# A change to a kernel

A Trainium2 kernel in raw Bass. Each change is traced through the code before it is run; then its result is given, and at the end why.

## The inputs

From the reference program:

~~~python
D_MODEL = 1024
BATCH = 1
SEQ = 1024
DEPTH = 2
DEC_BATCH = 8
DEC_SEQ = 4
PAST_LEN = 2048
PAGE_SIZE = 128
N_A = DEPTH // 2
N_B = DEPTH - N_A
POOL_WINDOWS = (2, 4, 8, 16)
N_POOL_GROUPS = len(POOL_WINDOWS)
W_A = 2 * D_MODEL
GW = W_A // N_POOL_GROUPS
POOL_BUF = max(POOL_WINDOWS) - 1
HEAD_DIM = 64
N_HEADS = D_MODEL // HEAD_DIM
W_B = N_HEADS * HEAD_DIM
Q_BLOCK = 128
EPS = 1e-6
NEG = -1e30
F_BIAS_CENTER = 3.0
kernel_name = 'yoco_pool_forgetting_attention_step'
_drawn_inputs = setup_inputs
def setup_inputs(seed: int = 0) -> dict:
    key = jax.random.key(seed)
    ks = jax.random.split(key, 24)
    f32 = jnp.float32
    n_pages = PAST_LEN // PAGE_SIZE
    n_used = DEC_BATCH * n_pages
    n_phys = n_used + n_used // 4
    nrm = lambda k, s, sc: jax.random.normal(k, s, f32) * sc
    page_table = jax.random.permutation(ks[0], n_phys)[:n_used].reshape(DEC_BATCH, n_pages).astype(jnp.int32)
    kv_w = jnp.concatenate([
        nrm(ks[1], (D_MODEL, 2 * W_B), D_MODEL ** -0.5),
        nrm(ks[2], (D_MODEL, N_HEADS), 0.1 * D_MODEL ** -0.5)], axis=1)
    return {
        'x_prompt': nrm(ks[3], (BATCH, SEQ, D_MODEL), 1.0),
        'x_sample': nrm(ks[4], (DEC_BATCH, DEC_SEQ, D_MODEL), 1.0),
        'state_pool': nrm(ks[5], (N_A, DEC_BATCH, POOL_BUF, W_A), 1.0),
        'cache_k': nrm(ks[6], (n_phys, PAGE_SIZE, N_HEADS, HEAD_DIM), 1.0),
        'cache_v': nrm(ks[7], (n_phys, PAGE_SIZE, N_HEADS, HEAD_DIM), 1.0),
        'cache_logf': jax.nn.log_sigmoid(F_BIAS_CENTER + nrm(ks[8], (n_phys, PAGE_SIZE, N_HEADS), 0.5)),
        'page_table': page_table,
        'c_prompt': nrm(ks[9], (BATCH, D_MODEL), 1.0),
        'c_sample': nrm(ks[10], (DEC_BATCH, D_MODEL), 1.0),
        'ada_w': nrm(ks[11], (DEPTH, D_MODEL, 3 * D_MODEL), 0.5 * D_MODEL ** -0.5),
        'ada_b': nrm(ks[12], (DEPTH, 3 * D_MODEL), 0.02),
        'pre_g': 1.0 + nrm(ks[13], (DEPTH, D_MODEL), 0.05),
        'post_g': 1.0 + nrm(ks[14], (DEPTH, D_MODEL), 0.05),
        'a_in_w': nrm(ks[15], (N_A, D_MODEL, 2 * W_A), D_MODEL ** -0.5),
        'a_grp_w': nrm(ks[16], (N_A, N_POOL_GROUPS, GW, GW), GW ** -0.5),
        'a_scale': 1.0 + nrm(ks[17], (N_A, W_A), 0.1),
        'a_out_w': nrm(ks[18], (N_A, W_A, D_MODEL), W_A ** -0.5),
        'kv_g': 1.0 + nrm(ks[19], (D_MODEL,), 0.05),
        'kv_w': kv_w,
        'f_b': F_BIAS_CENTER + nrm(ks[20], (N_HEADS,), 0.5),
        'b_in_w': nrm(ks[21], (N_B, D_MODEL, 2 * W_B), D_MODEL ** -0.5),
        'b_out_w': nrm(ks[22], (N_B, W_B, D_MODEL), W_B ** -0.5),
    }
def setup_inputs(seed=0):
    import zlib
    import numpy as np
    out = dict(_drawn_inputs(seed))
    spreads = {}
    factors = {'cache_logf': 3.233, 'post_g': 2.787}
    for name, (base, spread) in spreads.items():
        noise = np.random.default_rng([zlib.crc32(name.encode()), seed]).standard_normal(out[name].shape)
        drawn = base * np.exp(spread * noise) if base else spread * noise
        out[name] = __import__('jax').numpy.asarray(drawn.astype(out[name].dtype))
    for name, factor in factors.items():
        out[name] = (out[name] * factor).astype(out[name].dtype)
    return out
~~~

## The kernel

This version passes the check below. Parts that the changes do not touch are left out, as marked.

~~~python
from contextlib import ExitStack
import concourse.bass as bass
from concourse import mybir
ALU = mybir.AluOpType
ACT = mybir.ActivationFunctionType
AX_X = mybir.AxisListType.X
F32 = mybir.dt.float32
F32R = mybir.dt.float32r
I32 = mybir.dt.int32
P = 128
D = 1024
KD = D // P
SEQ = 1024
QB = SEQ // P
NB = 8
NT = 4
NS = NB * NT
# ... lines 18 to 30 left out
NH = 16
HD = 64
NP = NH // 2
PAGE = 128
NPG = 16
PAST = NPG * PAGE
NR = NH * NT
# ... lines 38 to 45 left out
QUAD = 32
# ... lines 47 to 104 left out
def build(nc, x_prompt, x_sample, state_pool, cache_k, cache_v, cache_logf, page_table, c_prompt,
# ... lines 106 to 125 left out
    def sem(name):
        stage_sems.append(nc.alloc_semaphore(name))
        return stage_sems[-1]
# ... lines 129 to 136 left out
    def scratch(name, shape):
        return nc.dram_tensor(name, shape, F32, kind="Internal").ap()
# ... lines 139 to 145 left out
    negF_d = scratch("negF_d", (NH, SEQ))
    G_d = scratch("G_d", (NB * NH, PAST + NS))
# ... lines 148 to 157 left out
    def w_tiles(mat, k0, kt, n0, n):
        return mat[k0 * P:(k0 + kt) * P, n0:n0 + n].rearrange("(k p) n -> p k n", p=P)
# ... lines 160 to 166 left out
    Ftok = keep.take("Ftok", [P, QB, NH])
    lf_s = keep.take("lf_s", [NS, NH])
# ... lines 169 to 176 left out
    LF_at = top - NPG * NB * NH * 4
    upper = Arena(LF_at)
    LF = upper.take("LF", [P, NPG, NB * NH])
# ... lines 180 to 198 left out
    def b_t(ap):
        return ap[:, :, 1:NCOND].unsqueeze(3).broadcast_to([P, KD, NB, NT])
    class NormedTranspose:
# ... lines 202 to 213 left out
        def parts(self, lo, hi):
            nt = len(self.targets)
            for n in range(lo, hi):
                g, k = self.rounds[n]
                for i, (k0, A, B) in enumerate(self.targets):
                    yield n * nt + i, k0, A, B, g, k, n
# ... lines 220 to 239 left out
        def act(self, act, lo=0, hi=None):
            for m, k0, A, B, g, k, n in self.parts(lo, len(self.rounds) if hi is None else hi):
# ... lines 242 to 248 left out
        def pool(self, pool, lo=0, hi=None):
            for m, k0, A, B, g, k, n in self.parts(lo, len(self.rounds) if hi is None else hi):
                if m % 2:
                    self.low_part(pool, m, k0, g, k)
        def dve(self, dve, link, lo=0, hi=None):
            tmp, hi = self.tmp, len(self.rounds) if hi is None else hi
            every = [(k0, g, k) for _, k0, _, _, g, k, _ in self.parts(0, len(self.rounds))]
            for m, k0, A, B, g, k, n in self.parts(lo, hi):
# ... lines 257 to 260 left out
                if B is not None:
                    ins = dve.tensor_scalar(t, src, A[:, k, 0:1], B[:, k, 0:1], ALU.mult, ALU.add)
# ... lines 263 to 276 left out
            for k0, A, B in self.targets:
# ... lines 278 to 280 left out
                for k in range(KD):
                    if B is not None:
                        bc = A[:, k, 1:NCOND].unsqueeze(2).broadcast_to([P, NB, NT])
# ... lines 284 to 287 left out
                if B is not None:
                    for k in range(KD):
                        bc = B[:, k, 1:NCOND].unsqueeze(2).broadcast_to([P, NB, NT])
# ... lines 291 to 295 left out
    def stage_entry():
# ... lines 297 to 308 left out
        scT = a.take("scT", [P, KD, QUAD])
# ... lines 310 to 323 left out
        ada.append(Arena(actL_at + (KD + GT) * SLOT).take("ada2", [P, 4 * BANK]))
# ... lines 325 to 330 left out
        for r, (n, k) in enumerate(items):
            count[r % 3] += 64 if k == KD else 32 if n == 1 else 16
            landings.append(count[r % 3])
        PH = KD
        jobs, kinds = [], []
        for gr in range(NG):
            c0 = gr * GT * P
            for i in range(GT):
                jobs.append(w_tiles(a_in_w[0], 0, KD, c0 + i * P, P))
                kinds.append(("u", gr, i))
            for i0 in range(0, GT, 2):
                for i in (i0, i0 + 1):
                    jobs.append(w_tiles(a_in_w[0], 0, KD, W_A + c0 + i * P, P))
                    kinds.append(("z", gr, i))
                for i in (i0, i0 + 1):
                    jobs.append(w_tiles(a_grp_w[0, gr], 0, GT, i * P, P))
                    kinds.append(("m", gr, i))
# ... lines 348 to 369 left out
        with nc.Block() as block:
            @block.sync
            def _(sp):
                def condition(r):
# ... lines 374 to 383 left out
                    if k == KD:
                        for q, (l, c) in enumerate(COLS[n]):
                            sp.dma_start(buf[q * QUAD:q * QUAD + NCOND, 0:BANK],
                                         ada_b[l:l + 1, c:c + BANK].broadcast_to([NCOND, BANK])).then_inc(landed, 16)
# ... lines 388 to 433 left out
            def _(pe):
                def condition(r):
                    n, k = items[r]
                    pe.wait_ge(s_ad[r % 3], landings[r])
                    for q in range(4):
                        mm = pe.matmul(ps[q * QUAD:(q + 1) * QUAD, 4 if n == 0 else 6, :], scT[:, k, :],
# ... lines 440 to 530 left out
            def _(act):
# ... lines 532 to 573 left out
                for n, (kind, gr, i) in enumerate(kinds):
                    j = gr * GT + i
                    A = acc[n % 2]
                    if kind == "m":
                        late_g.append(j)
                        continue
                    act.wait_ge(w["used"], n + 1)
                    if kind == "u":
# ... lines 582 to 592 left out
                        late_u.append(j)
# ... lines 594 to 601 left out
                    if gr == 1 and kind == "z" and i == GT - 1:
                        act.wait_ge(s_mrow, 2)
                        r = 2 * KD + 1
                        for q, (l, c) in enumerate(COLS[1]):
                            act.dma_start(gate_d[l, :, c - 2 * D:c - 2 * D + BANK],
                                          ada[r % 3][q * QUAD:q * QUAD + NCOND, 0:BANK]).then_inc(s_gates, 16)
# ... lines 608 to 614 left out
            def _(dve):
# ... lines 616 to 621 left out
                def modulation(n, l):
# ... lines 623 to 625 left out
                    for q in range(2):
                        k = slice(4 * q, 4 * q + 4)
                        ins = dve.scalar_tensor_tensor(
                            out=modA[:, l, k, :], in0=m[:, 2 + q, :, 0:NCOND], scalar=1.0,
                            in1=preg[:, l, k].unsqueeze(2).broadcast_to([P, 4, NCOND]), op0=ALU.add, op1=ALU.mult)
# ... lines 631 to 738 left out
    class GroupTranspose:
        def __init__(self, tag, targets, tmp):
# ... lines 741 to 744 left out
            for m in range(len(TOKEN_GROUPS) * KD * len(targets)):
                e = m % 2 if m >= (len(TOKEN_GROUPS) - 1) * KD * len(targets) else 0
                count[e] += 1
                self.lower.append((e, count[e]))
        def parts(self, g):
            nt = len(self.targets)
            for k in range(KD):
                for i, (k0, A, B) in enumerate(self.targets):
                    yield (g * KD + k) * nt + i, k0 + k, A, B, k
# ... lines 754 to 773 left out
        def act(self, act, g):
            n = self.cols(g).stop - self.cols(g).start
            for m, slot, A, B, k in self.parts(g):
# ... lines 777 to 783 left out
        def pool(self, pool, g):
            for m, slot, A, B, k in self.parts(g):
                if self.lower[m][0] == 1:
                    self.low_part(pool, g, m, slot)
        def dve(self, dve, g):
            c = self.cols(g)
            n, late = c.stop - c.start, []
            for m, slot, A, B, k in self.parts(g):
# ... lines 792 to 796 left out
                if B is not None:
                    ins = dve.tensor_scalar(t, src, A[:, k, 0:1], B[:, k, 0:1], ALU.mult, ALU.add)
# ... lines 799 to 801 left out
                if self.lower[m][0] == 0:
                    late.append((m, slot))
# ... lines 804 to 807 left out
        def dve_sample(self, dve, link):
# ... lines 809 to 816 left out
            for k0, A, B in self.targets:
                hi, lo = (x[:, k0:k0 + KD, SEQ:T] for x in (actH, actL))
                for k in range(KD):
                    if B is not None:
                        bc = A[:, k, 1:NCOND].unsqueeze(2).broadcast_to([P, NB, NT])
# ... lines 822 to 825 left out
                if B is not None:
                    for k in range(KD):
                        bc = B[:, k, 1:NCOND].unsqueeze(2).broadcast_to([P, NB, NT])
# ... lines 829 to 832 left out
    def stage_token_out(layer, mat, nk, load, x_src, targets):
# ... lines 834 to 857 left out
        with nc.Block() as block:
            @block.sync
            def _(sp):
                for g, tiles in enumerate(TOKEN_GROUPS):
                    for k in range(nk):
# ... lines 863 to 867 left out
                        if g == 0 and k == 4:
                            sp.dma_start(G[:, 0, :], gate_d[layer, 0:1, :].broadcast_to([P, D])).then_inc(s_g, 16)
                            sp.dma_start(postg[:, :], post_g[layer:layer + 1, :].broadcast_to([P, D])).then_inc(s_g, 16)
                            for b in range(NB):
                                sp.dma_start(G[b * NT:(b + 1) * NT, 1, :],
                                             gate_d[layer, 1 + b:2 + b, :].broadcast_to([NT, D])).then_inc(s_gs, 16)
# ... lines 874 to 1011 left out
    def stage_projections():
# ... lines 1013 to 1016 left out
        fx = a.take("fx", [NH, T])
        fe = a.take("fe", [NH, T])
        lfT = a.take("lfT", [NH, T])
        F = a.take("F", [NH, SEQ])
        fb = a.take("fb", [NH, 1])
        lrow = a.take("lrow", [P, TT, NH])
        kinds = [("k", p) for p in range(NP)] + [(x, p) for x in "vqz" for p in range(NP)]
        kinds.insert(2, ("f", 0))
        W = NH * HD
        col = {"k": (kv_w, 0), "v": (kv_w, W), "f": (kv_w, 2 * W), "q": (b_in_w[0], 0), "z": (b_in_w[0], W)}
        jobs = [w_tiles(col[x][0], 0, KD, col[x][1] + p * P, NH if x == "f" else P) for x, p in kinds]
# ... lines 1028 to 1051 left out
        with nc.Block() as block:
            @block.sync
            def _(sp):
# ... lines 1055 to 1059 left out
                for j, src in enumerate(jobs):
                    stream_weight(sp, w, j, src)
                    for t in range(4 * j, min(4 * j + 4, NB * NPG)):
                        sp.reg_load(reg, pt[0:1, t:t + 1])
                        page = bass.ds(sp.snap(reg, min_val=0, max_val=n_phys - 1), 1)
                        sp.dma_start(LF[:, t % NPG, t // NPG * NH:(t // NPG + 1) * NH],
# ... lines 1066 to 1071 left out
            def _(pe):
# ... lines 1073 to 1088 left out
                for i in range(TT):
                    r = rows_of(i)
                    mm = pe.transpose(ps[0:r, 0, i * NH:(i + 1) * NH], lfT[:, i * P:i * P + r], ident[0:NH, 0:NH])
                for i in range(QB):
                    mm = pe.transpose(ps[:, 0, (TT + i) * NH:(TT + i + 1) * NH], F[:, i * P:(i + 1) * P],
                                      ident[0:NH, 0:NH])
# ... lines 1095 to 1135 left out
            def _(dve):
                split_first_low(dve, w, jobs[0])
                dve.memset(F[:, :], 1.0).then_inc(s_ones, 1)
                for n, x in enumerate(kinds):
                    if x[0] == "f":
                        dve.wait_ge(w["used"], n + 1)
                        dve.wait_ge(s_fb, 16)
                        dve.tensor_scalar(as_thirds(fx[:, :]), acc[n % 2][0:NH, :, 0:CH], fb[:, 0:1], None,
# ... lines 1144 to 1160 left out
                link(dve, dve.tensor_copy(lrow[:, 0:QB, :], ps[:, 0, 0:QB * NH].rearrange("p (i h) -> p i h", h=NH)))
                link(dve, dve.tensor_copy(lf_s[:, :], ps[0:NS, 0, QB * NH:TT * NH]))
                link(dve, dve.tensor_copy(Ftok[:, :, :], ps[:, 0, TT * NH:(TT + QB) * NH].rearrange(
                    "p (i h) -> p i h", h=NH)))
                dve.tensor_copy(lrow[0:NS, QB, :], lf_s[:, :]).then_inc(s_lrow, 1)
    def stage_attention():
        a = Arena(act_at)
        HG, QUAD = 4, 32
        GC = D // HG
        KG = 4
        NBLK = QB + 1
        KT_at = a.at
        KT = a.take("KT", [P, 2, NP, KG * P])
        KT_end = a.at
        qT = a.take("qT", [P, 2, SEQ])
        kT = a.take("kT", [P, 2, SEQ])
        zT = a.take("zT", [P, 2, SEQ])
        Vt = a.take("Vt", [P, 2, QB, P])
        nF = a.take("nF", [P, 2, 2, SEQ])
        Sb = a.take("Sb", [P, 2, 2, NBLK * P])
        PT = a.take("PT", [P, 2, 2, BANK])
        nmax = a.take("nmax", [P, 2, 2, 2])
        rsum = a.take("rsum", [P, 2, 2, 2])
        rinv = a.take("rinv", [P, 2, 2, 2])
        diag = a.take("diag", [P, 2, 2, 2, P])
        ones = a.take("ones64", [P, HD])
        q_s = a.take("q_s", [P, NP, NS])
        k_s = a.take("k_s", [P, NP, NS])
        z_s = a.take("z_s", [P, NP, NS])
        v_s = a.take("v_s", [NS, D])
        qblk = a.take("qblk", [P, NP, NB, QUAD])
        Sd = a.take("Sd", [P, 2, PAST + NS])
        PTd = a.take("PTd", [P, NPG, HG, QUAD])
        PTn = a.take("PTn", [NS, HG * QUAD])
        O_sb = a.take("O_sb", [P, GC])
        B = a.take("B", [P, 2, PAST + NS])
        nmask = a.take("nmask", [P, 2 * NS - NT])
        pmax = a.take("pmax", [P, 2, 8])
        dstat = a.take("dstat", [P, 2, 4])
        ogp = a.take("ogp", [P, 2, SEQ])
        ogs = a.take("ogs", [P, NP, NS])
        assert a.at <= K_at, a.at - K_at
        a = Arena(K_at)
        K = a.take("K", [P, KR, D])
        V = a.take("V", [P, VR, D])
        b = Arena(KT_at + NP * KG * P * 4)
        X = b.take("X", [NS, NB, NH])
        bm = b.take("bm", [NS, NB, NH])
        tsel = b.take("tsel", [NS, NT])
        one = b.take("one", [P, 1])
        mpre = b.take("mpre", [P, P // NT, 2 * NS - NT])
        assert b.at <= KT_end
        LT, G = B[:, 0, 0:PAST + NT], B[:, 1, :]
        UN = NPG
        PAGES = NB * NPG
        V0 = UN + 6
        STEPS = PAGES + V0 + 1
        RN = NP * QB // 2
        LONG, SHORT = 0, 1
        G_NS, G_PTD, G_PTN, G_OS = 0, (4, 7, 8, 9), 5, 6
        NGR = NPG // KG
        def blocks(R):
            p, i = R // 4, R % 4
            return p, (QB - 1 - i, i)
        def chunk(R, c):
            p, (iL, iS) = blocks(R)
            if c < 2:
                return iL, 4 * c, (4 if c == 0 else iL - 3), 4 * c * P
            return iS, 0, iS + 1, (iL + 1) * P
        def row(R, u):
            p, i = blocks(R)
            return slice(0, (i[0] + 1) * P) if u == LONG else slice((i[0] + 1) * P, NBLK * P)
        def side_work(s):
            g, r = s % UN, s // UN - 1
            if r < 0:
                return None
            if g == G_NS and r < NB:
                return "score", r, 0
            if g in G_PTD and r < NB:
                return "probs", r, G_PTD.index(g)
            if g == G_PTN and r < NB:
                return "new", r, 0
            if g == G_OS and 1 <= r <= NB:
                return "sample", r - 1, 0
            return None
        s_set = sem("s_set")
        s_qk = [sem(f"s_qk{i}") for i in range(2)]
        s_Vt = [sem(f"s_Vt{i}") for i in range(2)]
        s_z = [sem(f"s_z{i}") for i in range(2)]
        s_nF = [sem(f"s_nF{i}") for i in range(2)]
        s_K = [sem(f"s_K{i}") for i in range(KR)]
# ... lines 1252 to 1258 stand in the diff
        s_Kt, s_Ka, s_Kd, s_sc, s_rowe = (sem(n) for n in ("s_Kt", "s_Ka", "s_Kd", "s_sc", "s_rowe"))
        s_ogd = [sem(f"s_ogd{i}") for i in range(2)]
        s_dmax, s_dexp, s_dinv = sem("s_dmax"), sem("s_dexp"), sem("s_dinv")
        s_pv, s_osb = sem("s_pv"), sem("s_osb")
        s_side, s_side_read = sem("s_side"), sem("s_side_read")
        link, plink = chainer("dve_chain5"), chainer("pool_chain5")
        k_rows, v_rows = cache_k.rearrange("g k h d -> g k (h d)"), cache_v.rearrange("g k h d -> g k (h d)")
        sides_before = [sum(side_work(x) is not None for x in range(s)) for s in range(STEPS + 1)]
        loads = []
        for t in range(PAGES):
            loads.append((t - KR + 0.3, "K", t))
            loads.append((t + V0 - VR - 0.4, "V", t))
# ... lines 1271 to 1278 stand in the diff
            def _(sp):
                def query_load(p, what):
                    i = p % 2
                    if p >= 2:
                        sp.wait_ge(s_S, 12 * (p - 1))
                    src, dst = (qT_d, qT) if what == "q" else (kT_d, kT)
                    sp.dma_start(dst[:, i], src[p, :, 0:SEQ]).then_inc(s_qk[i], 16)
                def forget_load(p, h):
                    i = p % 2
                    if p >= 2:
                        sp.wait_ge(s_bias, 24 * (p - 1))
                    sp.dma_start(nF[:, i, h], negF_d[2 * p + h:2 * p + h + 1, :].broadcast_to([P, SEQ])).then_inc(
                        s_nF[i], 16)
                def gate_load(p):
                    i = p % 2
                    if p >= 2:
                        sp.wait_ge(s_gate, 4 * (p - 1))
                    sp.dma_start(zT[:, i], zT_d[p, :, 0:SEQ]).then_inc(s_z[i], 16)
                def value_load(p):
                    i = p % 2
                    if p >= 2:
                        sp.wait_ge(s_O, 12 * (p - 1))
                    sp.dma_start(Vt[:, i], vp[:, :, p * P:(p + 1) * P]).then_inc(s_Vt[i], 16)
                sp.dma_start(q_s[:, :, :], qT_d[:, :, SEQ:T].rearrange("k p n -> p k n")).then_inc(s_set, 16)
                sp.dma_start(k_s[:, :, :], kT_d[:, :, SEQ:T].rearrange("k p n -> p k n")).then_inc(s_set, 16)
                sp.dma_start(z_s[:, :, :], zT_d[:, :, SEQ:T].rearrange("k p n -> p k n")).then_inc(s_set, 16)
                sp.dma_start(v_s[:, :], vs).then_inc(s_set, 16)
                reg = sp.alloc_register("page5")
# ... lines 1307 to 1322 stand in the diff
                forget_load(0, 1)
                gate_load(0)
                value_load(0)
                for _, what, t in loads:
                    if what in ("q", "k"):
                        query_load(t, what)
                    elif what in ("nF0", "nF1"):
                        forget_load(t, int(what[-1]))
                    elif what == "z":
                        gate_load(t)
                    elif what == "Vt":
                        value_load(t)
                    elif what == "B":
                        bias_load(t)
                    elif what == "K":
                        if t >= KR:
                            sp.wait_ge(s_Kt, t - KR + 1)
                        sp.dma_start(K[:, t % KR], k_rows[page(t)].rearrange("a k n -> (a k) n")).then_inc(
                            s_K[t % KR], 16)
                    else:
                        if t == 0:
                            sp.wait_ge(s_lT5, 1)
                        if t >= VR:
                            sp.wait_ge(s_pv, t - VR + 1)
                        sp.dma_start(V[:, t % VR], v_rows[page(t)].rearrange("a k n -> (a k) n")).then_inc(
                            s_V[t % VR], 16)
            @block.gpsimd
            def _(pool):
                pool.memset(qblk[:, :, :, :], 0.0).then_inc(s_ones, 1)
                pool.memset(B[:, 0, :], 0.0).then_inc(s_ones, 1)
                pool.memset(bm[:, :, :], 1.0).then_inc(s_ones, 1)
                pool.memset(one[:, :], 1.0).then_inc(s_ones, 1)
                pool.memset(mpre[:, :, :], 1.0).then_inc(s_ones, 1)
                pool.memset(ones[:, :], 1.0).then_inc(s_ones, 1)
                pool.wait_ge(s_ones, 6)
                v = bm[:, :, :]
                plink(pool, pool.affine_select(out=v, in_=v, compare_op=ALU.is_ge, fill=0.0, base=0,
                                               pattern=[[-NT, NB], [0, NH]], channel_multiplier=1))
                pool.affine_select(out=v, in_=v, compare_op=ALU.is_ge, fill=0.0, base=NT - 1,
                                   pattern=[[NT, NB], [0, NH]], channel_multiplier=-1).then_inc(s_c, 1)
                v, n = mpre[:, :, :], 2 * NS - NT
                plink(pool, pool.affine_select(out=v, in_=v, compare_op=ALU.is_ge, fill=0.0, base=NS - NT,
                                               pattern=[[-NT, P // NT], [-1, n]], channel_multiplier=1))
                plink(pool, pool.affine_select(out=v, in_=v, compare_op=ALU.is_ge, fill=0.0, base=NT - 1,
                                               pattern=[[NT, P // NT], [0, n]], channel_multiplier=-1))
                pool.affine_select(out=v, in_=v, compare_op=ALU.is_ge, fill=0.0, base=-(NS - NT),
                                   pattern=[[0, P // NT], [1, n]], channel_multiplier=0).then_inc(s_c, 1)
                def mask(R, u):
                    at = row(R, u)
                    pool.wait_ge(s_bias, 6 * R + (4 if u == LONG else 6))
                    blk = Sb[:, R % 2, :, at.stop - P:at.stop]
                    pool.affine_select(out=blk, in_=blk, compare_op=ALU.is_ge, fill=NEG, base=0,
                                       pattern=[[0, 2], [-1, P]], channel_multiplier=1).then_inc(s_mask, 1)
                def reciprocals(R, u):
                    pool.wait_ge(s_rinv, 2 * R + u + 1)
                    if R >= 2 and u == LONG:
                        pool.wait_ge(s_norm, R - 1)
                    for h in range(2):
                        pool.tensor_scalar(diag[:, R % 2, u, h, :], ident[:, :], rinv[:, R % 2, u, h:h + 1], None,
                                           ALU.mult).then_inc(s_diag, 1)
                mask(0, LONG)
                mask(0, SHORT)
                mask(1, LONG)
                reciprocals(0, LONG)
                for R in range(RN):
                    reciprocals(R, SHORT)
                    if R + 1 < RN:
                        mask(R + 1, SHORT)
                        reciprocals(R + 1, LONG)
                    if R + 2 < RN:
                        mask(R + 2, LONG)
            @block.tensor
            def _(pe):
                for g in range(NPG):
                    mm = pe.transpose(ps[:, g // 4, g % 4 * P:(g % 4 + 1) * P], LF[:, g, :], ident[:, :])
                mm.then_inc(s_lT5, 1)
                pe.wait_ge(s_X, 2)
                pe.matmul(ps[:, 4, 0:NT], X[:, :, :].rearrange("p b h -> p (b h)"), tsel[:, :],
                          start=True, stop=True).then_inc(s_newf, 1)
                def scores(R, c):
# ... lines 1403 to 1454 left out
                def page_scores(j):
                    bq = j // NGR
                    pe.wait_ge(s_Ka, KG * (j + 1))
                    pe.wait_ge(s_Kd, KG * (j + 1))
                    if j:
                        pe.wait_ge(s_rowe, j)
                    for c in range(NP // HG):
                        for q in range(HG):
                            k = q * (NP // HG) + c
                            mm = pe.matmul(ps[q * QUAD:(q + 1) * QUAD, 3, :], qblk[:, k, bq, :], KT[:, j % 2, k, :],
                                           start=c == 0, stop=c == NP // HG - 1)
                    mm.then_inc(s_sc, 1)
                def page_values(t):
                    bq, g = t // NPG, t % NPG
                    out = ps[:, 4, bq % 2 * GC:(bq % 2 + 1) * GC]
                    if g == 0:
                        pe.wait_ge(s_side_read, sides_before[UN * (bq + 1) + G_PTN] + 1)
                        if bq:
                            pe.wait_ge(s_osb, bq)
                        for q in range(HG):
                            pe.matmul(out[q * QUAD:(q + 1) * QUAD], PTn[:, q * QUAD:(q + 1) * QUAD],
                                      v_s[:, q * GC:(q + 1) * GC], start=True, stop=False)
                    if g % KG == 0:
                        pe.wait_ge(s_side_read, sides_before[UN * (bq + 1) + G_PTD[g // KG]] + 1)
                    pe.wait_ge(s_V[t % VR], 16 * (t // VR + 1))
                    for q in range(HG):
                        mm = pe.matmul(out[q * QUAD:(q + 1) * QUAD], PTd[:, g, q, :], V[:, t % VR, q * GC:(q + 1) * GC],
                                       start=False, stop=(g == NPG - 1))
                    mm.then_inc(s_pv, 1)
                def side(s, what, r, part):
                    pe.wait_ge(s_Ka, min(s + 1, PAGES))
                    if s >= PAGES:
                        pe.wait_ge(s_side_read, sides_before[s])
                    if what == "score":
                        for c in range(NP // HG):
                            for q in range(HG):
                                k = q * (NP // HG) + c
                                mm = pe.matmul(ps[q * QUAD:(q + 1) * QUAD, 6, 0:NS], qblk[:, k, r, :], k_s[:, k, :],
                                               start=c == 0, stop=c == NP // HG - 1)
# ... lines 1494 to 1497 left out
                    elif what == "new":
                        mm = pe.transpose(ps[0:NS, 6, 0:P], Sd[:, r % 2, PAST:PAST + NS], ident[:, :])
                    else:
                        pe.wait_ge(s_dexp, r + 1)
                        for g in range(KG):
                            at = (KG * part + g) * P
# ... lines 1504 to 1508 left out
                pe.wait_ge(s_qst, 4)
                pe.wait_ge(s_set, 64)
                pe.wait_ge(s_ones, 6)
                for s in range(STEPS):
                    R, k = s // 4, s % 4
                    if s < PAGES:
                        if sides_before[s]:
                            pe.wait_ge(s_side_read, sides_before[s])
# ... lines 1517 to 1523 left out
                    if V0 <= s < V0 + PAGES:
# ... lines 1525 to 1527 left out
                    if 0 < s <= PAGES and s % KG == 0:
                        page_scores(s // KG - 1)
# ... lines 1530 to 1536 left out
            def _(act):
                act.wait_ge(s_lT5, 1)
                act.wait_ge(s_c, 1)
                act.copy(LT[:, 0:PAST].rearrange("p (b n) -> p b n", b=4), ps[:, 0:4, :]).then_inc(s_LT, 1)
                act.wait_ge(s_newf, 1)
                act.copy(LT[:, PAST:PAST + NT], ps[:, 4, 0:NT]).then_inc(s_LT, 1)
                act.wait_ge(s_G, 1)
                act.dma_start(G_d, G[:, :]).then_inc(s_Gd, 16)
# ... lines 1545 to 1557 left out
                for s in range(STEPS):
                    R, k = s // 4, s % 4
                    r, work = s // UN - 1, side_work(s)
                    if s < PAGES:
                        act.wait_ge(s_Kt, s + 1)
                        if s >= 2 * KG:
                            act.wait_ge(s_sc, s // KG - 1)
                        act.copy(KT[:, s // KG % 2, 0:4, s % KG * P:(s % KG + 1) * P],
                                 ps[:, 6, :].rearrange("p (c n) -> p c n", c=4)).then_inc(s_Ka, 1)
                    if R < RN and k < 3:
                        probs_out(R, k, 0)
                    if work and work[0] == "probs":
                        act.wait_ge(s_side, sides_before[s] + 1)
                        h = KG * work[2]
                        act.copy(PTd[:, h:h + KG, :, :],
                                 ps[:, 6, :].rearrange("p (g q r) -> p g q r", g=KG, q=HG)).then_inc(s_side_read, 1)
                    if work and work[0] == "new":
                        act.wait_ge(s_side, sides_before[s] + 1)
                        act.copy(PTn[:, :], ps[0:NS, 6, 0:P]).then_inc(s_side_read, 1)
                    if R + 1 < RN and k in (1, 2):
                        exps(R + 1, LONG, k - 1)
                    if R < RN and k < 3:
                        probs_out(R, k, 1)
                    if R + 1 < RN and k == 3:
                        exps(R + 1, SHORT, 0)
                        exps(R + 1, SHORT, 1)
                    if s >= V0 and (s - V0) % NPG == NPG - 1:
                        bv = (s - V0) // NPG
                        if bv < NB:
                            act.wait_ge(s_pv, NPG * (bv + 1))
                            act.wait_ge(s_dinv, bv + 1)
                            if bv:
                                act.wait_ge(s_side, sides_before[UN * (bv + 1) + G_OS] + 1)
                            act.activation(O_sb[:, :], ps[:, 4, bv % 2 * GC:(bv % 2 + 1) * GC], ACT.Copy,
                                           scale=dstat[:, bv % 2, 2:3]).then_inc(s_osb, 1)
                    if 0 <= r < NB and s % UN == 2:
                        st = dstat[:, r % 2]
                        act.wait_ge(s_dmax, r + 1)
                        act.activation(Sd[:, r % 2, :], Sd[:, r % 2, :], ACT.Exp, bias=st[:, 0:1],
                                       accum_out=st[:, 1:2]).then_inc(s_dexp, 1)
                    if 0 <= r < NP and s % UN == 2:
                        act.wait_ge(s_gate, 4 * (r + 1))
                        act.dma_start(og_d[r, :, 0:SEQ], ogp[:, r % 2]).then_inc(s_ogd[r % 2], 16)
                act.wait_ge(s_side_read, sides_before[STEPS])
                act.dma_start(og_d[:, :, SEQ:T].rearrange("k p n -> p k n"), ogs[:, :, :]).then_inc(s_ogd[0], 16)
                act.wait_ge(s_ogd[0], 16 * (NP // 2 + 1))
                act.wait_ge(s_ogd[1], 16 * (NP // 2))
            @block.vector
            def _(dve):
                dve.wait_ge(s_c, 1)
                dve.tensor_tensor(X[:, :, :], bm[:, :, :], lf_s[:, :].unsqueeze(1).broadcast_to([NS, NB, NH]),
                                  ALU.mult).then_inc(s_X, 1)
                dve.tensor_reduce(tsel[:, :], ident[0:NS, 0:NS].rearrange("p (b t) -> p t b", t=NT), AX_X,
                                  ALU.add).then_inc(s_X, 1)
                def logits(R, c):
                    i, b0, w, at = chunk(R, c)
                    p = R // 4
                    dve.wait_ge(s_S, 3 * R + c + 1)
                    if R >= 2 and c != 1:
                        dve.wait_ge(s_PT, 6 * (R - 2) + (4 if c == 0 else 6))
                    if R % 4 == 0 and c == 0:
                        dve.wait_ge(s_nF[p % 2], 32 * (p // 2 + 1))
                    for h in range(2):
                        dve.scalar_tensor_tensor(out=Sb[:, R % 2, h, at:at + w * P],
                                                 in0=nF[:, p % 2, h, b0 * P:(b0 + w) * P],
                                                 scalar=Ftok[:, i, 2 * p + h:2 * p + h + 1], in1=ps[:, h, 0:w * P],
                                                 op0=ALU.add, op1=ALU.add).then_inc(s_bias, 1)
                def row_max(R, u):
                    dve.wait_ge(s_mask, 2 * R + u + 1)
                    dve.tensor_reduce(nmax[:, R % 2, u, :], Sb[:, R % 2, :, row(R, u)], AX_X, ALU.max,
                                      negate=True).then_inc(s_max, 1)
                def invert(R, u):
                    dve.wait_ge(s_exp, 4 * R + 2 * u + 2)
                    dve.reciprocal(rinv[:, R % 2, u, :], rsum[:, R % 2, u, :]).then_inc(s_rinv, 1)
                def gate(R):
                    p, i = R // 4, R % 4
                    dve.wait_ge(s_O, 3 * R + 3)
                    dve.wait_ge(s_norm, R + 1)
                    if i == 0:
                        dve.wait_ge(s_z[p % 2], 16 * (p // 2 + 1))
                        if p >= 2:
                            dve.wait_ge(s_ogd[p % 2], 16 * (p // 2))
                    at = slice(i, QB - i, QB - 1 - 2 * i)
                    og, z = (x[:, p % 2].rearrange("p (i n) -> p i n", n=P)[:, at, :] for x in (ogp, zT))
                    o, inv = (ps[:, 5, x * P:(x + 2) * P].rearrange("p (i n) -> p i n", n=P) for x in (0, 2))
                    link(dve, dve.tensor_tensor(z, inv, z, ALU.mult))
                    dve.tensor_tensor(og, o, z, ALU.mult).then_inc(s_gate, 1)
# ... lines 1645 to 1652 stand in the diff
                    dve.tensor_tensor(Sd[:, bq % 2, at], ps[:, 3, :], B[:, bq % 2, at], ALU.add).then_inc(s_rowe, 1)
                    dve.wait_ge(s_rowe, j + 1)
                    link(dve, dve.tensor_reduce(pmax[:, bq % 2, g:g + 1], Sd[:, bq % 2, at], AX_X, ALU.max))
                def new_rows(bq):
                    new = slice(PAST, PAST + NS)
                    dve.tensor_tensor(Sd[:, bq % 2, new], ps[:, 6, 0:NS], B[:, bq % 2, new], ALU.add).then_inc(s_side_read, 1)
                    dve.wait_ge(s_side_read, sides_before[UN * (bq + 1)] + 1)
                    link(dve, dve.tensor_tensor(Sd[:, bq % 2, new], Sd[:, bq % 2, new],
                                                nmask[:, NS - NT - NT * bq:2 * NS - NT - NT * bq], ALU.add))
                    link(dve, dve.tensor_reduce(pmax[:, bq % 2, NGR:NGR + 1], Sd[:, bq % 2, new], AX_X, ALU.max))
                dve.wait_ge(s_LT, 2)
                n = PAST + NT
                link(dve, dve.tensor_tensor_scan(LT[:, :], one[:, 0:1].broadcast_to([P, n]), LT[:, :], 0.0,
                                                 op0=ALU.mult, op1=ALU.add))
                dve.tensor_scalar(G[:, 0:PAST], LT[:, 0:PAST], LT[:, n - 1:n], -1.0, ALU.subtract, ALU.mult)
                dve.tensor_scalar(G[:, PAST:PAST + NS].rearrange("p (b t) -> p b t", b=NB),
                                  LT[:, PAST:n].unsqueeze(1).broadcast_to([P, NB, NT]), LT[:, n - 1:n], -1.0,
                                  ALU.subtract, ALU.mult).then_inc(s_G, 1)
                for c in range(3):
                    logits(0, c)
                    if c:
                        row_max(0, c - 1)
                logits(1, 0)
                logits(1, 1)
                dve.wait_ge(s_set, 64)
                for h in range(2):
                    for c in range(2):
                        r, at = slice(h * HD, (h + 1) * HD), (2 * c + h) * NT
                        dve.tensor_copy(qblk[r, c::2, :, at:at + NT],
                                        q_s[r, c::2, :].rearrange("p k (b t) -> p k b t", t=NT)).then_inc(s_qst, 1)
                dve.wait_ge(s_c, 2)
                link(dve, dve.tensor_reduce(nmask[:, :], mpre[:, :, :].rearrange("p h c -> p c h"), AX_X, ALU.add))
                link(dve, dve.tensor_scalar(nmask[:, :], nmask[:, :], 1.0, -NEG, ALU.subtract, ALU.mult))
                invert(0, LONG)
                for s in range(STEPS):
                    R, k = s // 4, s % 4
                    r, work = s // UN - 1, side_work(s)
                    if s < PAGES:
                        dve.wait_ge(s_Kt, s + 1)
                        if s >= 2 * KG:
                            dve.wait_ge(s_sc, s // KG - 1)
                        dve.tensor_copy(KT[:, s // KG % 2, 4:8, s % KG * P:(s % KG + 1) * P],
                                        ps[:, 7, :].rearrange("p (c n) -> p c n", c=4)).then_inc(s_Kd, 1)
                    if R < RN and k == 0:
                        invert(R, SHORT)
                        if R + 1 < RN:
                            row_max(R + 1, LONG)
                    if work:
                        what, n, part = work
                        if what == "score":
                            dve.wait_ge(s_side, sides_before[s] + 1)
                            new_rows(n)
                        elif what == "sample":
                            dve.wait_ge(s_side, sides_before[s] + 1)
                            o4 = ps[:, 6, 0:GC].rearrange("p (c q i t) -> p c q i t", c=2, q=HG, t=NT)
                            for c in range(2):
                                for h in range(2):
                                    rows, at = slice(h * HD, (h + 1) * HD), slice(n * NT, (n + 1) * NT)
                                    ins = dve.tensor_tensor(ogs[rows, c::2, at], o4[rows, c, :, 2 * c + h, :],
                                                            z_s[rows, c::2, at], ALU.mult)
                            ins.then_inc(s_side_read, 1)
                    if R + 1 < RN and k == 1:
                        logits(R + 1, 2)
                    if R + 2 < RN and k >= 2:
                        logits(R + 2, k - 2)
                    if s > KG and s % KG == 1 and s <= PAGES + 1:
                        page_rows(s // KG - 1)
                    if k == 0 and 0 < R <= RN:
                        gate(R - 1)
                    if R + 1 < RN and k == 2:
                        row_max(R + 1, SHORT)
                    if R + 1 < RN and k == 3:
                        invert(R + 1, LONG)
                    if 0 <= r < NB and s % UN == 1:
                        dve.tensor_reduce(dstat[:, r % 2, 0:1], pmax[:, r % 2, 0:NGR + 1], AX_X, ALU.max,
                                          negate=True).then_inc(s_dmax, 1)
                    if 0 <= r < NB and s % UN == 3:
                        dve.wait_ge(s_dexp, r + 1)
                        dve.reciprocal(dstat[:, r % 2, 2:3], dstat[:, r % 2, 1:2]).then_inc(s_dinv, 1)
    def stage_last():
# ... lines 1733 to 1763 left out
        with nc.Block() as block:
            @block.sync
            def _(sp):
# ... lines 1767 to 1772 left out
                sp.dma_start(G[:, 0, :], gate_d[1, 0:1, :].broadcast_to([P, D])).then_inc(s_g, 16)
                sp.dma_start(postg[:, :], post_g[1:2, :].broadcast_to([P, D])).then_inc(s_g, 16)
                for b in range(NB):
                    sp.dma_start(G[b * NT:(b + 1) * NT, 1, :], gate_d[1, 1 + b:2 + b, :].broadcast_to([NT, D])).then_inc(s_gs, 16)
# ... lines 1777 to 1799 left out
            def _(pe):
# ... lines 1801 to 1807 left out
                def sample_strips():
                    pe.wait_ge(s_samp, 16)
                    for i in range(KD // 4):
                        for c in range(2):
                            for q in range(4):
                                k = 4 * i + q
                                mm = pe.matmul(ps[q * QUAD:(q + 1) * QUAD, 2 * PART + c, :], samp[:, k, :],
# ... lines 1815 to 1911 left out
_OUTS = [(1, SEQ, D), (NB, NT, D), (1, 1, HIST, W_A), (1, NB, HIST, W_A), (1, SEQ, NH, HD), (1, SEQ, NH, HD),
         (1, SEQ, NH), (NB, NT, NH, HD), (NB, NT, NH, HD), (NB, NT, NH)]
def kernel(**inputs):
# ... lines 1915 to 1920 left out
    for name in _INS:
        a = _np.ascontiguousarray(inputs[name])
        arrays[f"in_{name}_dram"] = a
        args.append(nc.dram_tensor(f"in_{name}_dram", a.shape, _mybir.dt.from_np(a.dtype), kind="ExternalInput").ap())
    for i, shape in enumerate(_OUTS):
        args.append(nc.dram_tensor(f"out_{i}_dram", shape, _mybir.dt.float32, kind="ExternalOutput").ap())
# ... lines 1927 to 1929 left out
~~~

## The check

Each version is built for the chip and then run in the instruction-level simulator with its race detector on. The run must end, and the outputs must be finite and agree with the reference within bounds. A version can fail by a data race, a semaphore race, a deadlock, NaN or inf, wrong values, a read of memory that it has not written, or a refusal by the build. The simulator fills memory that was never written with NaN and refuses most reads of bytes that still belong to an earlier tile. The race detector takes semaphore waits and drains, with what follows from them, as order. Queue order serves between TensorE's matmuls and transposes, except in the row-tile case below; on another engine it does not order a compute instruction's write after an earlier compute instruction's read, whatever the distance. It also counts as data races, when nothing orders them, two engines on one PSUM bank and 32-partition quadrant, reads included; two matmuls from different row tiles of one tiling mode into one bank and quadrant; and two Pool instructions in which different Q7 cores both read or both write the same 16 partitions, the cores being counted from each operand's start partition. A wait on an engine's compute instruction covers its earlier compute instructions. Most reads of SBUF or PSUM bytes last written under another tensor's name are refused, padding included.

## Change 1, to the kernel above

~~~diff
--- before.py
+++ after.py
@@ -1252,7 +1252,7 @@
         s_V = [sem(f"s_V{i}") for i in range(VR)]
         s_c, s_ones = sem("s_cst5"), sem("s_ones5")
         s_lT5, s_LT, s_X, s_newf, s_G, s_Gd = (sem(n) for n in ("s_lT5", "s_LT", "s_X", "s_newf", "s_G", "s_Gd"))
-        s_qst, s_B = sem("s_qst"), [sem(f"s_B{i}") for i in range(2)]
+        s_qst, s_B = sem("s_qst"), [sem(f"s_B{i}") for i in range(4)]
         s_S, s_bias, s_mask, s_max, s_exp = (sem(n) for n in ("s_S", "s_bias", "s_mask", "s_max", "s_exp"))
         s_rinv, s_diag, s_norm = sem("s_rinv"), sem("s_diag"), sem("s_norm")
         s_PT, s_PTe, s_O, s_gate = (sem(n) for n in ("s_PT", "s_PTe", "s_O", "s_gate"))
@@ -1271,8 +1271,8 @@
         for p in range(1, NP):
             for n, what in enumerate(("q", "k", "nF0", "nF1", "Vt", "z")):
                 loads.append((UN * p - 20 + 2 * n, what, p))
-        for bq in range(NB):
-            loads.append((UN * bq - 8 if bq else 1.0, "B", bq))
+        for j in range(PAGES // KG):
+            loads.append((KG * j - 4.9 if j > 1 else 1.0 + j, "B", j))
         loads.sort()
         with nc.Block() as block:
             @block.sync
@@ -1307,16 +1307,20 @@
                 def page(t):
                     sp.reg_load(reg, pt[0:1, t:t + 1])
                     return bass.ds(sp.snap(reg, min_val=0, max_val=n_phys - 1), 1)
-                def bias_load(bq):
-                    if bq < 2:
+                def bias_load(j):
+                    bq, g = j // NGR, j % NGR
+                    if j == 0:
                         sp.wait_ge(s_Gd, 16)
-                    else:
-                        sp.wait_ge(s_rowe, NGR * (bq - 1))
+                    if j >= NGR:
+                        sp.wait_ge(s_rowe, j - NGR + 1)
+                    if g == NGR - 1 and bq >= 2:
+                        sp.wait_ge(s_side_read, sides_before[UN * (bq - 1)] + 1)
+                    n0, n1 = KG * g * P, PAST + NS if g == NGR - 1 else KG * (g + 1) * P
                     for q in range(HG):
                         at = bq * NH + q * NH // HG
-                        sp.dma_start(B[q * QUAD:q * QUAD + NR // HG, bq % 2, :],
-                                     G_d[at:at + NH // HG, :].unsqueeze(1).broadcast_to([NH // HG, NT, PAST + NS])).then_inc(
-                            s_B[bq % 2], 16)
+                        sp.dma_start(B[q * QUAD:q * QUAD + NR // HG, bq % 2, n0:n1],
+                                     G_d[at:at + NH // HG, n0:n1].unsqueeze(1).broadcast_to([NH // HG, NT, n1 - n0])).then_inc(
+                            s_B[j % 4], 16)
                 query_load(0, "q")
                 query_load(0, "k")
                 forget_load(0, 0)
@@ -1645,8 +1649,8 @@
                 def page_rows(j):
                     bq, g = j // NGR, j % NGR
                     dve.wait_ge(s_sc, j + 1)
+                    dve.wait_ge(s_B[j % 4], 16 * HG * (j // 4 + 1))
                     if g == 0:
-                        dve.wait_ge(s_B[bq % 2], 16 * HG * (bq // 2 + 1))
                         if bq >= 2:
                             dve.wait_ge(s_side, sides_before[UN * (bq - 1) + G_PTD[-1]] + 1)
                     at = slice(KG * g * P, KG * (g + 1) * P)
~~~

### Trace

1. The hunks in order.
 - Hunk 1: `s_B` grows from two semaphores to four.
 - Hunk 2: the `loads` list gets 32 "B" entries (PAGES // KG = 128 // 4), one per group of four pages, where it had eight, one per sequence. Times are 1.0, 2.0, then 4j - 4.9.
 - Hunk 3: `bias_load(j)` loads columns n0:n1 of `B[:, bq % 2]`, four DMAs per j, on `s_B[j % 4]`. Its waits are on `s_Gd`, `s_rowe` and `s_side_read`.
 - Hunk 4: `page_rows(j)` waits on `s_B[j % 4]` for every j. The g == 0 wait on the whole row of `B` is gone.

2. Semaphore counts. Each j adds 4 x 16 = 64 to `s_B[j % 4]`, and the wait is `16 * HG * (j // 4 + 1)`. For j = 0 that is 64, for j = 4 it is 128 on `s_B[0]`, and for j = 31 it is 512 on `s_B[3]`, after loads 3, 7, ..., 31, which are eight of them. The counts agree. Can two loads mix on one semaphore? Load j waits `s_rowe` >= j - 3. The increment number j - 3 is that of `page_rows(j - 4)`, which itself waited for the full count of load j - 4. Four DMAs within one load share the semaphore, but the wait is for all 64. No mixing.

3. Column ranges. g = 0 gives 0:512, g = 1 gives 512:1024, g = 2 gives 1024:1536, and g = 3 gives 1536:2080 (PAST + NS = 2048 + 32). They tile the old row of 2080. The destination is 16 partitions at starts 0, 32, 64, 96. The source is 4 rows broadcast over 4 tokens, [4, 4, n], matching 16 rows. The DMA form is the one used before with shorter runs of 2 KiB or more, so descriptor counts stay small.

4. First writes of the halves of `B`. `LT` is `B[:, 0, 0:PAST + NT]` and `G` is `B[:, 1, :]`. Load 0 waits `s_Gd` >= 16, which follows `s_G`. The DVE instruction with that increment is the last reader of `LT`, and it also closes the earlier DVE reads. Loads 1 to 3 are issued by SP after that same wait, and SP's issue is later than it. Loads 4 to 7 overwrite `G`, whose DMA out to `G_d` is complete by the same wait, and `G_d` is written in full before any load reads it. Rows 16 to 31 of each quadrant keep values written through `B`, so nothing unwritten is read there.

5. Write after read in later sequences. Load 8 (bq = 2, g = 0) overwrites what `page_rows(0)` read, and it waits `s_rowe` >= 5. Load 11 writes 1536:2080, which includes the 32 new columns read by `new_rows(0)`. It waits `s_side_read` >= `sides_before[16] + 1`, and `new_rows(0)` puts its increment on exactly the `B`-reading `tensor_tensor` at step 16. Load 31 (bq = 7) waits for `new_rows(5)` at step 96 likewise. This direction is covered.

6. Deadlock. Load j sits at 4j - 4.9 in SP's list and needs `page_rows(j - 4)`, which DVE runs at step 4(j - 3) + 1 = 4j - 11. That is about six steps earlier. The `s_side_read` wait of load 4bq + 3 sits at 16bq + 7.1 and needs step 16(bq - 1). The consumer of load j is at step 4j + 5, after its place. K and V loads keep their places and their own waits. For j = 0 and j = 1 the list gives 1.0 and 2.0, and load 0 waits only for the prologue as before. No cycle shows in the printed lines.

7. Read after write in `page_rows`. It reads `B[:, bq % 2, at]` with `at` = 512g : 512(g + 1), after the wait for that very load. For g = 3 the range ends at 2048. All covered.

8. The other reader of `B` is `new_rows`: `dve.tensor_tensor(Sd[:, bq % 2, new], ps[:, 6, 0:NS], B[:, bq % 2, new], ALU.add)` with `new` = 2048:2080. It has no `s_B` wait of its own. Before the change, the g == 0 wait of `page_rows(4bq)` covered the whole row. Which wait covers those columns now? They arrive with load 4bq + 3, so only `s_B[3]` can tell.

9. The DVE loop by hand. `page_rows(s // KG - 1)` runs where s % 4 == 1 and s > 4: j = 0 at s = 5, j = 1 at s = 9, j = 2 at s = 13, j = 3 at s = 17. `side_work(16)` has g = 0, r = 0, hence ("score", 0, 0), so `new_rows(0)` runs at s = 16. At that point DVE has waited on `s_B[0]`, `s_B[1]` and `s_B[2]` only; the first wait on `s_B[3]` comes at s = 17, one step later. Middle trip: `new_rows(3)` at s = 64, `page_rows(15)` at s = 65, last bias wait that of j = 14 at s = 61. Last: `new_rows(7)` at s = 128, `page_rows(31)` at s = 129. Every sequence has the same order.

10. Is there an indirect edge from load 3 to step 16? `new_rows(0)` waits `s_side`, set by PE's score side work, which waits on `s_Ka`, `s_qst`, `s_set` and the like, whose printed producers read no `B`. DVE also waits `s_Kt`, fed through `s_K`, by K loads that SP issues after load 3 (place 7.1). That shows load 3 was issued, not that it landed. The Trainium skill's DMA page says that completion is not FIFO per issuing engine and that only the full semaphore count proves data has landed. The K loads carry other semaphores. Lines 1494 to 1497 and 1517 to 1523 on PE are left out and cannot be judged. Nothing printed awaits `s_B[3]` outside `page_rows`.

11. Does the time gap help? Load 3 is issued around step 7 and read at step 16, so the values would probably be right in the simulated timing. The race detector accepts waits and not distance, so the DMA's write of `B[..., 0, 2048:2080]` against the DVE read is unordered on any schedule. The bytes were written earlier by the Pool memset and the scan, so even an early read would be finite.

12. Weighing. Capacity of `B`, write-after-read edges, counts and progress close. The one fault is the read in `new_rows`, which lost the cover of the removed g == 0 wait because it runs one step before the g = 3 wait. It is present for all eight sequences and first met at step 16. The forecast is a data race in SBUF between load 4bq + 3 and `new_rows(bq)`.

Verdict before the run: it fails with a data race (chance of passing: 4 in 100).

### Result

The version passed the check. It also gave the right result on a Trainium2 chip.

## Why change 1 passed

A near version failed with a data race:

~~~text
RaceCondition: Single-core race (core 0)
WRITE(B_11362) without proper synchronization with prior op WRITE(B_11362) which is Pool instruction #299, but this WRITE is only synchronized with Pool instructions through #297. The current op is SDMA packets on HWDGE queue of SP (qSPDynamicHW) engines 0,1,2,3 (#360 on engine 0).
Prior Instruction I-13930 :  PL Memset out=[dt.float32@B_11362_set:[[4160, 128], [1, 2080]]] mode=Const constant=0  update:S[s_ones5]++1
[cut]
~~~

From that version to this one:

~~~diff
--- before.py
+++ after.py
@@ -1273,5 +1273,5 @@
                 loads.append((UN * p - 20 + 2 * n, what, p))
         for j in range(PAGES // KG):
-            loads.append((KG * j - 4.9 if j else 1.0, "B", j))
+            loads.append((KG * j - 4.9 if j > 1 else 1.0 + j, "B", j))
         loads.sort()
         with nc.Block() as block:
~~~

Load 1 has no `s_Gd` wait of its own: `bias_load` has `if j == 0: sp.wait_ge(s_Gd, 16)`. It depends on SP issuing load 0 first. In the near version load 1 sorts at 4 - 4.9 = -0.9, ahead of load 0 at 1.0. It then writes `B` unordered with the Pool `memset(B[:, 0, :], 0.0)`, the pair the message names (I-13930, SP synchronized only through #297, memset #299). Now `1.0 + j` puts load 1 at 2.0, and the wait covers it.

The other weak place is `new_rows(bq)`, which reads columns 2048:2080 one step before the `s_B[3]` wait. Its cover is likely the K stream. Load 3 sits at 7.1 and K page 16 at 16.3 - KR. DVE waits `s_Kt` >= 17 at step 16. For bq = 7 the pair is 119.1 and 127.3 - KR. The order holds at both places for any KR up to 8. The printed `take` calls before K sum to 180,912 bytes a partition, which in the roughly 208 KiB that the Trainium skill's SBUF page calls usable leaves at most seven 4 KiB slots for K and V together, so KR is at most 6. The deciding rule is the Trainium skill's DMA page: a semaphore increment lands only after every earlier write from that SDMA engine. The K load's 128 partitions use all 16 engines; the bias load's 4 source rows use the lowest 4, and the message shows engines 0,1,2,3. PE's wait on `s_K` is in omitted lines.

The trace in hindsight. Step 10 went wrong. It said of the K loads, "That shows load 3 was issued, not that it landed", and took "not FIFO per issuing engine" to mean that no later DMA covers an earlier one. The page's warning is narrower: a later DMA on few engines says nothing about the other engines of an earlier, wider one. Here the earlier DMA is narrow (dims 16 and 4, so k = 4) and the later is wide (k = 16), with its engines including those four. Full completion of the K page therefore implies load 3's writes. The shapes, the list times and the sizes that bound KR were all printed. Step 8 had already closed the question too early with "so only `s_B[3]` can tell": a later DMA's full count can also show that those columns have landed.

Step 11's "unordered on any schedule" and step 12's race fall with it. Step 4 was right that SP issues load 1 after the `s_Gd` wait, but it did not say that this rests on the sorted time 2.0; step 6 listed 1.0 and 2.0 without asking why they were special.

To carry over. When a bulk load is split and its pieces go into a sorted issue list, check that the piece carrying the shared wait sorts first. Before calling a DMA write unordered, compare its SDMA engines with those of later DMAs of the same queue whose full count the reader has awaited.
